# A change to a kernel

A Trainium2 kernel in Tile. Each change is traced through the code before it is run; then its result is given, and at the end why.

## The inputs

From the reference program:

~~~python
D_MODEL = 1024
BATCH = 1
SEQ = 2048
DEPTH = 1
MLSTM_HEADS = 4
MLSTM_HEAD_DIM = 128
MLSTM_WIDTH = MLSTM_HEADS * MLSTM_HEAD_DIM
MLSTM_CHUNK = 128
N_GATES = 4 * MLSTM_HEADS
MLA_HEADS = 4
QK_NOPE = 128
QK_ROPE = 64
V_HEAD = 128
Q_LORA = 256
KV_LORA = 128
MLA_WIDTH = MLA_HEADS * V_HEAD
Q_BLOCK = 128
ROPE_THETA = 10000.0
D_MIX = MLSTM_WIDTH + MLA_WIDTH
OFF_Q = 0
OFF_K = OFF_Q + MLSTM_WIDTH
OFF_V = OFF_K + MLSTM_WIDTH
OFF_O = OFF_V + MLSTM_WIDTH
OFF_G = OFF_O + MLSTM_WIDTH
OFF_CQ = OFF_G + N_GATES
OFF_CKV = OFF_CQ + Q_LORA
OFF_KR = OFF_CKV + KV_LORA
IN_COLS = OFF_KR + QK_ROPE
D_FF = 2816
CONV_WIDTH = 3
PLE_DIM = 256
EPS = 1e-6
kernel_name = 'hybrid_mlstm_mla_convffn_block'
_drawn_inputs = setup_inputs
def setup_inputs(seed: int = 0) -> dict:
    key = jax.random.key(seed)
    ks = jax.random.split(key, 24)
    f32 = jnp.float32
    def nrm(k, shape, scale):
        return jax.random.normal(k, shape, f32) * scale
    def gain(k, shape):
        return 1.0 + 0.02 * jax.random.normal(k, shape, f32)
    gate_i = nrm(ks[4], (DEPTH, 2, MLSTM_HEADS), 0.1)
    gate_f = jnp.linspace(3.0, 6.0, MLSTM_HEADS, dtype=f32) + nrm(ks[5], (DEPTH, 2, MLSTM_HEADS), 0.1)
    b_gates = jnp.stack([gate_i, gate_f], axis=2).reshape(DEPTH, N_GATES)
    return {
        'x': nrm(ks[0], (BATCH, SEQ, D_MODEL), 1.0),
        'p': nrm(ks[1], (DEPTH, BATCH, SEQ, PLE_DIM), 1.0),
        'ln_mix_g': gain(ks[2], (DEPTH, D_MODEL)),
        'w_in': nrm(ks[3], (DEPTH, D_MODEL, IN_COLS), D_MODEL ** -0.5),
        'b_gates': b_gates,
        'conv_qk_w': nrm(ks[6], (DEPTH, CONV_WIDTH, 2 * MLSTM_WIDTH), CONV_WIDTH ** -0.5),
        'conv_qk_b': nrm(ks[7], (DEPTH, 2 * MLSTM_WIDTH), 0.02),
        'mlstm_norm_g': gain(ks[8], (DEPTH, MLSTM_WIDTH)),
        'q_norm_g': gain(ks[9], (DEPTH, Q_LORA)),
        'w_uq': nrm(ks[10], (DEPTH, Q_LORA, MLA_HEADS * (QK_NOPE + QK_ROPE)), Q_LORA ** -0.5),
        'kv_norm_g': gain(ks[11], (DEPTH, KV_LORA)),
        'w_ukv': nrm(ks[12], (DEPTH, KV_LORA, MLA_HEADS * (QK_NOPE + V_HEAD)), KV_LORA ** -0.5),
        'w_out': nrm(ks[13], (DEPTH, D_MIX, D_MODEL), D_MIX ** -0.5),
        'ln_ffn_g': gain(ks[14], (DEPTH, D_MODEL)),
        'w_up': nrm(ks[15], (DEPTH, D_MODEL, 2 * D_FF), D_MODEL ** -0.5),
        'conv_ffn_w': nrm(ks[16], (DEPTH, CONV_WIDTH, 2 * D_FF), CONV_WIDTH ** -0.5),
        'conv_ffn_b': nrm(ks[17], (DEPTH, 2 * D_FF), 0.02),
        'w_down': nrm(ks[18], (DEPTH, D_FF, D_MODEL), D_FF ** -0.5),
        'ple_norm_g': gain(ks[19], (DEPTH, D_MODEL)),
        'w_ple_gate': nrm(ks[20], (DEPTH, D_MODEL, D_MODEL), D_MODEL ** -0.5),
        'w_ple_proj': nrm(ks[21], (DEPTH, PLE_DIM, D_MODEL), PLE_DIM ** -0.5),
        'ple_post_g': gain(ks[22], (DEPTH, D_MODEL)),
        'final_g': gain(ks[23], (D_MODEL,)),
    }
def setup_inputs(seed=0):
    import zlib
    import numpy as np
    out = dict(_drawn_inputs(seed))
    spreads = {}
    factors = {'ln_mix_g': 4.211,
     'conv_qk_b': 64.0,
     'mlstm_norm_g': 31.963,
     'q_norm_g': 8.0,
     'kv_norm_g': 8.0,
     'ln_ffn_g': 4.344,
     'conv_ffn_b': 4.432,
     'ple_norm_g': 64.0,
     'ple_post_g': 56.512,
     'final_g': 8.462}
    for name, (base, spread) in spreads.items():
        noise = np.random.default_rng([zlib.crc32(name.encode()), seed]).standard_normal(out[name].shape)
        drawn = base * np.exp(spread * noise) if base else spread * noise
        out[name] = __import__('jax').numpy.asarray(drawn.astype(out[name].dtype))
    for name, factor in factors.items():
        out[name] = (out[name] * factor).astype(out[name].dtype)
    return out
~~~

## The kernel

This version passes the check below. Parts that the changes do not touch are left out, as marked.

~~~python
from contextlib import ExitStack
import itertools
from itertools import chain
import concourse.bass as bass
import concourse.tile as tile
from concourse import mybir
from concourse.masks import make_identity
from concourse._compat import with_exitstack
F32 = mybir.dt.float32
F32R = mybir.dt.float32r
BF16 = mybir.dt.bfloat16
AF = mybir.ActivationFunctionType
# ... lines 13 to 16 left out
P = 128
S = 2048
D = 1024
KT = D // P
NT = S // P
NH = 4
W_IN_COLS = 2512
OFF_K = 512
OFF_V = 1024
OFF_O = 1536
OFF_R = 2048
NREST = W_IN_COLS - OFF_R
DFF = 2816
NC2 = DFF // P
# ... lines 31 to 37 stand in the diff
def pause(n):
    for _ in range(n):
        yield
def _f(ap):
    return ap.bitcast(F32)
def _rot(kind, idx):
    idx = list(idx)
# ... lines 45 to 48 left out
class Block:
    def __init__(self, ctx, tc, d):
# ... lines 51 to 54 left out
        self.cst = ctx.enter_context(tc.tile_pool(name="cst", bufs=1))
        self.sm1 = ctx.enter_context(tc.tile_pool(name="sm1", bufs=1))
# ... lines 57 to 59 left out
        self.ident = self.cst.tile([P, P], F32, name="ident")
        make_identity(nc, self.ident)
        self.nhalf = self.cst.tile([P, 8], F32, name="nhalf")
        nc.vector.memset(self.nhalf, -0.5)
        self.gt = self.cst.tile([P, 16, 16], F32, name="gt")
        self.raw, self.ops, self.p1tag = {}, {}, None
# ... lines 66 to 73 left out
        self.wo_d = dt([NH, P, D], F32, name="wo_d")
# ... lines 75 to 77 left out
        self.r_d = dt([S], F32, name="r_d")
# ... lines 79 to 88 left out
    def at(self, tag, shape, dt=F32, name=None):
        pool = {"x": self.px, "w": self.pw}.get(tag[0], self.place)
        return pool.tile(shape, dt, name=name or f"pl_{tag}", tag=tag)
    def stat(self, n, name):
        t = self.smp.tile([P, 1 if n == 1 else 8], F32, name=name, tag="c1" if n == 1 else "c8")
        return t[:, 0:n]
    def split(self, src, hi, lo, act=True, sub=None):
        nc = self.nc
        if act:
            nc.scalar.copy(hi, src)
        else:
            nc.vector.tensor_copy(hi, src)
        (sub or nc.vector).tensor_tensor(lo, src, _f(hi), op=ALU.subtract)
    def split_g(self, src, g, hi, lo):
        nc = self.nc
        nc.scalar.activation(hi, src, AF.Copy, scale=g)
        nc.vector.scalar_tensor_tensor(lo, src, g, _f(hi), op0=ALU.mult, op1=ALU.subtract)
    def mm3(self, out, lh, ll, rh, rl, first, last, more=False):
# ... lines 107 to 109 left out
        mm(out, lh, rh, start=False, stop=last)
    def rsq(self, ssq, n, inv, r=None):
        nc = self.nc
        t = self.stat(n, "rsm")
        nc.gpsimd.tensor_scalar(t, ssq, inv, EPS, op0=ALU.mult, op1=ALU.add)
        r = self.stat(n, "rsr") if r is None else r
        nc.gpsimd.tensor_tensor(r, t, self.nhalf[:, :n], op=ALU.pow)
        return r
    def row_bcast(self, tile_, ap, n):
        self.nc.sync.dma_start(tile_, ap.unsqueeze(0).broadcast_to([P, n]))
        return tile_
    def run(self, out):
# ... lines 122 to 126 left out
        pools(left, "left", ("sc", 4))
        pools(right, "right", ("tr", 2), ("pv", 1), ("ml", 1))
# ... lines 129 to 136 left out
        left.close()
    def bank(self, shape=None, name="bk"):
        return self.psc.tile(shape or [P, 512], F32, name=name, tag="sc")
    def tbank(self, shape=None, name="tb"):
        return self.ptr.tile(shape or [P, 4, P], F32, name=name, tag="tr")
    def in_proj(self):
# ... lines 143 to 148 stand in the diff
            x = xs.pop(st)
            for kt in range(KT):
                self.mm3(ps[:, :NREST], x[:, 0, kt], x[:, 1, kt], ws[kt][:, 0, :NREST], ws[kt][:, 1, :NREST],
                         kt == 0, kt == KT - 1)
            return ps
# ... lines 154 to 178 stand in the diff
                if kt % 2 == 0:
                    raws.append(self.at(f"w{8 + kt // 2}", [P, 2, 512], name="wraw"))
                xr.append(self.at(f"t{kt}", [P, 512], name="x_c"))
                if kt < 2:
                    nc.sync.dma_start(raws[0][:, kt, :NREST], w_in[0, :, kt, OFF_R:OFF_R + NREST])
                    if kt == 0:
                        nc.scalar.dma_start(gcol, d["g_turned"])
# ... lines 186 to 188 left out
            ps = [self.bank() for _ in range(4)]
            acc = self.at("u2", [P, 512], name="x_a")
            for kt in range(KT):
# ... lines 192 to 195 left out
                self.split_g(raws[kt // 2][:, kt % 2, :NREST], gcol[:, kt:kt + 1], w[:, 0, :NREST], w[:, 1, :NREST])
                self.split(xr[kt], x[:, 0], x[:, 1])
                ws.append(w)
                for n, (a, e) in enumerate(((0, 0), (1, 0), (0, 1))):
                    for st in range(4):
                        nc.tensor.matmul(ps[st][:, :NREST], x[:, a, st * P:(st + 1) * P], w[:, e, :NREST],
                                         start=kt == 0 and n == 0, stop=kt == KT - 1 and n == 2)
                if kt:
                    sq = self.at(f"u{kt % 2}", [P, 512], name="x_q")
                    nc.scalar.activation(sq, xr[kt], AF.Square)
                    tt(acc, acc, sq, op=ALU.add)
# ... lines 207 to 214 stand in the diff
            rs = self.at(f"t{st % 2}", [P, 448], name="rs")
            nc.scalar.activation(rs, ps[:, 16:NREST], AF.Copy, scale=rx)
            sc = self.at(next(srot), [P, 6, 32], name="sc6")
            nc.sync.dma_start(sc[:, 0:2], d["rope"][st * P:(st + 1) * P])
            nn = self.at(f"t{2 + st % 3}", [P, 512], name="nn")
            ssq = self.stat(2, "ssq2")
# ... lines 221 to 243 stand in the diff
        ones = self.cst.tile([P, 4], F32, name="ones")
        nc.vector.memset(ones, 1.0)
# ... lines 246 to 252 stand in the diff
        def vo_load(k):
            r = vraw[k] = self.at(f"x{(4, 5, 8, 9)[k]}", [P, 4, 512], name="vr")
            for i in range(2):
                kt = k + 4 * i
                nc.sync.dma_start(r[:, 2 * i:2 * i + 2].rearrange("p a b -> p (a b)"),
                                  d["w_in"][0, kt * P:(kt + 1) * P, OFF_V:OFF_V + 1024])
        def vo_place(n, k):
            x = self.OPX[n][k // 2]
            if x not in vplaces:
                vplaces[x] = self.at(f"x{x}", [P, 2, 2, SB], F32R, "op")
            vo[n][k] = vplaces[x][:, k % 2, 0], vplaces[x][:, k % 2, 1]
            return vo[n][k]
        def vo_sums():
            for k in range(4):
                r0, r1, r2, r3 = [vraw[k][:, i] for i in range(4)]
                g1, g2 = gcol[:, k:k + 1], gcol[:, k + 4:k + 5]
                nc.scalar.activation(r0, r0, AF.Copy, scale=g1)
                self.split(r0, *vo_place("B11", k))
                yield
                stt(r1, r1, g1, r0, op0=ALU.mult, op1=ALU.subtract)
                self.split(r1, *vo_place("T1", k))
                yield
                stt(r1, r3, g2, r1, op0=ALU.mult, op1=ALU.subtract)
                self.split(r1, *vo_place("T2", k))
                yield
                tt(r0, r1, r0, op=ALU.subtract)
                yield
        def vo_late():
# ... lines 281 to 294 stand in the diff
                yield
            for k in range(4):
                self.split_g(b22[k // 2][:, k % 2], gcol[:, k + 4:k + 5], *vo_place("B22", k))
                yield
        def load_pair(p):
            raw = []
            for e, tag in enumerate(("w12", "w13", "w0", "w1")[p % 2 * 2:p % 2 * 2 + 2]):
# ... lines 302 to 370 stand in the diff
            pass
        def prod(out, w, x, more=False):
            n = 0
            for a, lo in ((0, 0), (1, 0), (0, 1)):
                for k in range(4):
                    nc.tensor.matmul(out, w[a][:, k * P:(k + 1) * P], vo[x][k][lo], start=not more and n == 0,
                                     stop=n == 11, skip_group_check=more)
                    n += 1
        def values(st, ps):
            t = self.at(("t5", "w7")[st % 2], [P, 512], name="vo")
            nc.vector.tensor_scalar(t, ps, rcol[:, st:st + 1], None, op0=ALU.mult)
            nc.sync.dma_start(self.v_d[st], t)
        def opens(st, t):
            nc.scalar.activation(t, t, AF.Sigmoid, scale=rcol[:, st:st + 1])
            tt(t, t, go, op=ALU.mult)
            nc.sync.dma_start(self.o_d[st], t)
        def rest_y(s):
            prod(s.y, s.ops["A22"], "T4", True)
            values(2 * s.p + 1, s.y)
        def rest_z(s):
            prod(s.z, s.ops["S4"], "B22", True)
            tt(s.c12, s.c12, s.z, op=ALU.add)
            opens(2 * s.p, s.c12)
        xh, xl = [[None] * 2 for _ in range(4)], [[None] * 2 for _ in range(4)]
        qrot = _rot("w", (13, 3, 4))
        def load_qx(c, f):
            hi, lo = [self.at(f"x{4 * c + 2 * f + e}", [P, 4, 512], F32R, f"x{'hl'[e]}{c}{f}") for e in range(2)]
            xh[c][f], xl[c][f] = hi, lo
            for i in range(2):
                ks = slice(2 * i, 2 * i + 2)
                raw = self.at(next(qrot), [P, 2, 512], name="qxr")
                nc.sync.dma_start(raw, d["x_turned"][:, 4 * f + 2 * i:4 * f + 2 * i + 2, c * 512:(c + 1) * 512])
                self.split(raw, hi[:, ks], lo[:, ks])
        urot, wrot = _rot("u", (0, 1, 2)), _rot("w", (10, 11, 6, 9))
        def load_qk(j):
            raw = self.at("w12", [P, KT, P], name="wraw")
            nc.sync.dma_start(raw, d["w_in"][0, :, j * P:(j + 1) * P].rearrange("(k p) c -> p k c", p=P))
            out = []
            for f in range(2):
                w = self.at(next(wrot), [P, 4, 2, P], F32R, "wqk")
                for k in range(4):
                    kt = 4 * f + k
                    self.split_g(raw[:, kt], gcol[:, kt:kt + 1], w[:, k, 0], w[:, k, 1])
# ... lines 414 to 421 stand in the diff
            s.z = self.tbank([P, 512], name="voz")
            if p < 2:
                nc.tensor.matmul(s.y, s.ops["A11"][0][:, 0:P], vo["B11"][0][0], start=True, stop=True)
            prod(x, s.ops["A11"], "B11")
            nc.scalar.copy(s.y, x)
            if p == last:
                load_qx(0, 0)
            prod(s.z, s.ops["S1"], "T1")
            s.p5 = self.at(("t3", "t2")[p % 2], [P, SB], name="p5")
# ... lines 431 to 438 stand in the diff
            if p == last:
                load_qx(1, 1)
# ... lines 441 to 465 stand in the diff
        load_qx(2, 1)
        for _ in gates:
            pass
        self.npair = -1
        H = S // 2
        side = chain(self.absorb(), self.q_up())
# ... lines 472 to 478 stand in the diff
        def block(j, c, bank):
            ws, h = wqk[j], c // 2
            if (j, h) not in us:
                u = us[j, h] = self.at(next(urot), [P, H + 2], name="u")
                e = h * (H + 1)
                nc.vector.memset(u[:, e:e + 1], 0.0)
            ps = bank()
            for kt in range(KT):
                f, k = divmod(kt, 4)
                self.mm3(ps, ws[f][:, k, 0], ws[f][:, k, 1], xh[c][f][:, k, :], xl[c][f][:, k, :],
                         kt == 0, kt == KT - 1)
                if kt % 2 and kt < KT - 1:
# ... lines 491 to 501 left out
        def taps(j, c):
            t = self.at(next(trot), [P, 512], name="ct")
            uu, o = us[j, c // 2], (c % 2) * 512
            nc.scalar.activation(t, uu[:, o:o + 512], AF.Identity, bias=cwt[:, 3, j:j + 1], scale=cwt[:, 0, j:j + 1])
            for tap in (1, 2):
                nc.vector.scalar_tensor_tensor(t, uu[:, o + tap:o + tap + 512], cwt[:, tap, j:j + 1], t,
# ... lines 508 to 515 left out
        with self.tc.manual_schedule(engines={mybir.EngineType.PE}):
# ... lines 517 to 598 left out
    def split_kv(self, raws, quarters):
        for i in quarters:
# ... lines 601 to 608 left out
            for e in range(2):
                sl = slice((i % 2) * 1024 + e * 512, (i % 2) * 1024 + e * 512 + 512)
                self.split(raws[i % 2][:, e * 512:e * 512 + 512], hi[:, sl], lo[:, sl])
    def absorb(self):
# ... lines 613 to 616 left out
        uk, uv = [self.at(("t4", "t5")[i], [P, NH, P], name="ukvt") for i in range(2)]
        for i, t in enumerate((uk, uv)):
            nc.sync.dma_start(t, d["w_ukv_turned"][:, i])
        self.wqr = []
        for kt in range(2):
            r = self.at(("w13", "w4")[kt], [P, 768], name="wqr")
            nc.sync.dma_start(r, d["w_uq"][0, kt * P:(kt + 1) * P, :])
            self.wqr.append(r)
        def load(h):
            r = self.at("w8", [P, D], name="wor")
# ... lines 627 to 629 left out
        yield from pause(3)
        for kt in range(2):
            ps = self.gbank([P, NH, P])
            for h in range(NH):
                mm(ps[:, h], uq[:, h, kt * P:(kt + 1) * P], uk[:, h], start=True, stop=True)
            nc.scalar.copy(self.wqr[kt].rearrange("p (h c) -> p h c", h=NH)[:, :, 0:P], ps)
            yield
        for h in range(NH):
            wh, wl = [self.at(t, [P, D], F32R, "woa") for t in ("w5", "w7")]
            self.split(raw, wh, wl)
            if h + 1 < NH:
# ... lines 641 to 647 stand in the diff
                self.mm3(ps, us[:, 0], us[:, 1], wh[:, fs], wl[:, fs], True, True)
                o = self.at(("t6", "w2")[hf], [P, 512], name="woo")
                nc.scalar.copy(o, ps)
                nc.sync.dma_start(self.wo_d[h, :, fs], o)
            yield
    def q_up(self):
        nc, d = self.nc, self.d
        wq = []
        for kt in range(2):
            w = [self.at(("w3", "w5", "w7", "w2")[2 * kt + i], [P, 768], F32R, "wq") for i in range(2)]
            self.split(self.wqr[kt], w[0], w[1])
            wq.append(w)
        rw = lambda kt, i: wq[kt][i].rearrange("p (h c) -> p h c", h=NH)[:, :, P:192]
        def load(c):
            raw = self.at("t4", [P, 2, 256], name="qraw")
# ... lines 663 to 665 left out
        for _ in range(3):
            yield
        for c in range(8):
            sl = slice(c * 256, (c + 1) * 256)
            cc = self.at("w8", [P, 2, 2, 256], F32R, "cq")
            self.split(raw, cc[:, 0], cc[:, 1])
# ... lines 672 to 680 left out
            for t in range(2):
# ... lines 682 to 688 left out
                tt = self.at("t5", [P, 4, NH, 32], name="qtt")
# ... lines 690 to 698 left out
                for i in range(2):
                    h = 2 * t + i
                    ws = slice(h * 192, h * 192 + P)
# ... lines 702 to 716 left out
    def gates(self):
# ... lines 718 to 726 left out
        V = nc.vector
# ... lines 728 to 750 left out
        pt = pbank()
# ... lines 752 to 774 left out
        pt = self.pml.tile([P, 2, 16], F32, name="gps", tag="ml")
        nc.tensor.matmul(pt, sel, mg, start=True, stop=True)
        rr = self.sm1.tile([P, 2, 16], F32, name="rr")
# ... lines 778 to 784 left out
        pt = self.pml.tile([P, 16], F32, name="gps", tag="ml")
# ... lines 786 to 789 left out
        pt = pbank()
# ... lines 791 to 797 left out
        nc.scalar.activation(em, em, AF.Exp, scale=-1.0)
# ... lines 799 to 815 left out
        pt = pbank()
        nc.tensor.transpose(pt, sb, self.ident)
        V.tensor_copy(cols["s"], pt)
    def mlstm(self):
# ... lines 820 to 871 left out
        for c in range(NT):
# ... lines 873 to 878 left out
            rows = []
# ... lines 880 to 908 left out
            sc = mbank([P, NH, P])
# ... lines 910 to 914 left out
            cst = [cf, cb]
# ... lines 916 to 943 left out
            ssq = self.stat(4, "dsq")
# ... lines 945 to 957 left out
    def attend_begin(self):
# ... lines 959 to 995 left out
        def expo(s, kb):
            if kb % 2 == 0:
                s.pe = self.at(next(prot), [P, 2, 512], name="pe")
            nc.scalar.activation(s.pe[:, kb % 2], s.banks[kb], AF.Exp, bias=s.nm, scale=ASCALE,
                                 accum_out=s.rs[:, kb:kb + 1])
# ... lines 1001 to 1005 left out
        self.steps = load_q, split_q, score_bank, start, soft, expo
# ... lines 1007 to 1020 left out
    def attend(self, side):
# ... lines 1022 to 1036 left out
        def pv(w, half):
            h, pr, pts = w.h, w.pr, w.pts
            if half == 0:
                w.ps = self.ppv.tile([P, 2, 256], F32, name="ppv", tag="pv")
# ... lines 1041 to 1054 left out
        order = "s0 E1 . s1 E2 . . t0 . s2 . E3 . t1 . s3 . . X e0 t2 . . t3 V . .".split()
        ends = "E1 t0 . E2 t1 . E3 t2 . t3 V . . . . . . . . .".split()
        rate = SIDE / (len(seq) * order.count("."))
        due = [0.0]
# ... lines 1059 to 1064 left out
        def sums(half):
# ... lines 1066 to 1073 left out
        self.o, last, self.orot = o, len(seq) - 1, _rot("t", range(6))
        for i, (h, qt) in enumerate(seq):
# ... lines 1076 to 1081 left out
            if i == last - 1:
                late = self.split_ops(("T2", "B21", "T3", "T4", "B22"))
# ... lines 1084 to 1121 left out
        for _ in side:
# ... lines 1123 to 1125 left out
        for _ in late:
            pass
    def opening(self, o):
        o.load(-8)
        ops, prep = self.split_ops(("B11", "T1")), chain(self.prep_a(-8), self.prep_b(-8))
        next(ops)
        yield from pause(3)
        for n, _ in enumerate(ops):
# ... lines 1134 to 1139 left out
        for _ in prep:
# ... lines 1141 to 1159 left out
    def osums(self):
        tt = self.nc.vector.tensor_tensor
# ... lines 1162 to 1177 left out
        self.cw = []
# ... lines 1179 to 1183 left out
    def ffn_taps(self, bank):
# ... lines 1185 to 1188 left out
        for a, cw in enumerate(self.cw):
            pc = bank[:, a * P:a * P + nct]
# ... lines 1191 to 1198 left out
    NUP = 2 * NC2
# ... lines 1200 to 1202 left out
    def sums(self):
# ... lines 1204 to 1210 left out
        kt = 8 * g + k + i // 2 * self.BLOCKS[3 + g][2]
        return self.d["w_down"][0, kt * P:(kt + 1) * P, i % 2 * SB:i % 2 * SB + SB]
    def sum4(self, src, dst, k=0, gain=None):
# ... lines 1214 to 1221 left out
        tt = nc.vector.tensor_tensor
        tt(t1, b12, b11, op=ALU.subtract)
        if gain:
            stt = nc.vector.scalar_tensor_tensor
# ... lines 1226 to 1241 left out
        kt = k + i // 2 * 4
# ... lines 1243 to 1283 left out
        for _ in range(n):
# ... lines 1285 to 1287 left out
        (blk, n, k), raw, _ = self.loaded.pop(0)
# ... lines 1289 to 1319 left out
    def down_load(self, i):
        nc = self.nc
        g, pr = divmod(i - self.NUP, 8)
# ... lines 1323 to 1334 left out
    def down_out(self, i, which=(0, 1)):
        g, pr = divmod(i - self.NUP, 8)
# ... lines 1337 to 1343 left out
        self.npair = getattr(self, "npair", -1) + 1
# ... lines 1345 to 1354 left out
        for _ in chain(self.prep_a(i), self.prep_b(i)):
            pass
    def prep_a(self, i):
        nc = self.nc
        tt = nc.vector.tensor_tensor
# ... lines 1360 to 1366 left out
        ops = self.ops[i] = {}
# ... lines 1368 to 1386 left out
    def prep_b(self, i):
        nc = self.nc
        tt = nc.vector.tensor_tensor
        b = i // NC2 if 0 <= i < self.NUP else 0
        flat = lambda t: t.rearrange("p k c -> p (k c)")
        raw, ops = self.raw.pop(i), self.ops[i]
        sg = raw[3] if b else flat(raw[0])
        if not b:
            sv, n = flat(raw[1]), sg.shape[1]
            lo, hi = slice(0, n // 2), slice(n // 2, n)
            tt(sg[:, lo], sv[:, hi], sg[:, lo], op=ALU.subtract)
            tt(sg[:, hi], sg[:, hi], sg[:, lo], op=ALU.subtract)
            yield
        ops["S2"], ops["S4"] = self.up_pair(sg)
        if 0 <= i < NC2:
            nc.sync.dma_start(self.s_d[i, 1], sg)
        yield
    def stream(self, out):
        nc = self.nc
        tt = nc.vector.tensor_tensor
        add = lambda o, a, b: tt(o, a, b, op=ALU.add)
# ... lines 1408 to 1411 left out
        class Pair:
            pass
        def prod(out, w, x, more=False, cols=slice(0, SB)):
            wh, wl = w
            ops = self.xop[x]
            first, last = not more, len(ops) - 1
            for a, lo in ((wh, 0), (wl, 0), (wh, 1)):
                for k, parts in enumerate(ops):
                    nc.tensor.matmul(out, a[:, k * P:(k + 1) * P], parts[lo][:, cols], start=first,
                                     stop=lo == 1 and k == last, skip_group_check=more)
                    first = False
        def rest_y(s):
            prod(s.y, s.ops["A22"], "T4", True)
            if s.acc:
                add(s.o[1][:, L], s.o[1][:, L], s.y)
                if s.out:
                    first.done(s, 1)
                    return
                nc.sync.dma_start(self.h2_d[2 * s.pr + 1], s.o[1])
                if s.i >= gate.first - 8:
                    gate.factor(s.o[1], 2 * s.pr + 1)
            elif s.gate:
                gate.part(s, 1, 0, s.y)
            else:
                nc.scalar.copy(s.uv[:, 2:2 + SB], s.y)
        def rest_z(s):
            prod(s.z, s.ops["S4"], "B22", True)
            if s.acc:
                add(s.o[0][:, H], s.o[0][:, H], s.z)
                if s.out:
                    first.done(s, 0)
                    return
                nc.sync.dma_start(self.h2_d[2 * s.pr], s.o[0])
                if s.i >= gate.first - 8:
                    gate.factor(s.o[0], 2 * s.pr)
            elif s.gate:
                add(s.c12, s.c12, s.z)
                gate.part(s, 0, 1, s.c12)
            else:
                add(s.ug[:, 2 + SB:2 + 2 * SB], s.ug[:, 2 + SB:2 + 2 * SB], s.z)
# ... lines 1452 to 1489 left out
        prev, n = None, blocks[-1][0] + blocks[-1][1]
        sums, wsums = self.sums(), chain(*[self.wsums(g) for g in range(3)])
        steps = {**{c: sums for c in (6, 9, 12, 15)}, **{NC2 + c: wsums for c in range(4, 15)}}
# ... lines 1493 to 1497 left out
        for i in range(blocks[0][0], n):
# ... lines 1499 to 1504 left out
            def side(at):
                bank = prev.spare if at % 2 and prev else s.spare
# ... lines 1507 to 1601 left out
            prev = s
        ET = mybir.EngineType
        with self.tc.manual_schedule(engines={ET.PE, ET.DVE, ET.Activation}):
# ... lines 1605 to 1620 left out
class Out:
    def __init__(self, b):
        self.b, self.nc, self.d = b, b.nc, b.d
        self.rot, self.tiles, self.next, self.norm = _rot("", ("w11", "u2", "u0", "u1", "w7")), None, [], {}
        self.parts = {}
    def tile(self, i, e):
        return i + 8 + 4 * e if i < -4 else 2 * i + 16 + e
    def load(self, i):
        b = self.b
        raw, self.rb = [], []
        for e in range(2):
            c = self.tile(i, e)
            raw.append(b.at(("w12", "w13", "w0", "w1")[i % 2 * 2 + e], [P, KT, P], name="yr"))
            self.nc.sync.dma_start(raw[e], b.y_d[c])
            self.rb.append(b.row_bcast(b.at(f"t{6 + e}", [P, SB], name="rb"), b.ri_d[c].rearrange("h t -> (h t)"), SB))
        b.raw[i] = raw
    def scale(self, i, e):
        a = self.b.raw[i][e][:, 4:8].rearrange("p h t -> p (h t)")
        self.nc.vector.tensor_tensor(a, a, self.rb[e], op=ALU.mult)
    def load_x(self, i, e):
        c = self.tile(i, e)
        t = self.b.at(next(self.rot), [P, D], name="xt")
        self.nc.sync.dma_start(t, self.d["x"][0, c * P:(c + 1) * P, :])
        if e == 0:
            self.next = [t]
            self.tiles = self.tiles or self.next
        else:
            self.tiles.append(t)
    def done(self, s, e):
        b, nc, t = self.b, self.nc, s.o[e]
        nc.sync.dma_start(b.h1_d[self.tile(s.i, e)], t)
        ssq = b.stat(2, "nt_s")
        for f in range(2):
            nc.scalar.activation(b.at("s2", [P, SB], BF16, "junk"), t[:, f * SB:f * SB + SB], AF.Square,
                                 accum_out=ssq[:, f:f + 1])
        s1 = b.stat(1, "nt_t")
        nc.gpsimd.tensor_tensor(s1, ssq[:, 0:1], ssq[:, 1:2], op=ALU.add)
# ... lines 1658 to 1664 stand in the diff
        xo = b.at(f"t{4 + f if i > -5 else 2 * e + f}", [P, 4, P], name="nt_o")
        pt = bank.rearrange("p (k t) -> p k t", t=P)
        for j in range(4):
            kt = f * 4 + j
            nc.tensor.transpose(pt[:, j], t[:, kt * P:(kt + 1) * P], b.ident)
        if i > -5:
            nc.scalar.copy(xo, pt)
        else:
            for j in range(4):
                nc.scalar.activation(xo[:, j], pt[:, j], AF.Copy, scale=b.g2[0][:, f * 4 + j:f * 4 + j + 1])
            self.parts[f, e] = xo
        nc.sync.dma_start(b.x2_d[:, f * 4:f * 4 + 4, c * P:(c + 1) * P], xo)
    def sum(self, i, n):
        b, p = self.b, self.parts
        o, x, y = ((p[0, 1], p[0, 1], p[0, 0]), (p[1, 1], p[1, 1], p[0, 1]), (p[0, 0], p[1, 1], p[0, 0]),
                   (p[1, 0], p[1, 0], p[1, 1]))[n]
        self.nc.vector.tensor_tensor(o, x, y, op=ALU.subtract)
        self.nc.sync.dma_start(b.t_d[0, n, :, :, (i + 8) * P:(i + 9) * P], o)
    def beside(self, s, at, bank):
# ... lines 1684 to 1693 stand in the diff
            for n in ((0,), (1,), (2, 3))[at - 4]:
                self.sum(i - 2, n)
        if (i, at) == (-8, 1):
            self.load(-7)
        if i < 0 and at == 5:
            self.load_x(i, 1)
            (self.load if i < -2 else b.up_load)(i + 2)
        if i < -1 and at == 6:
            self.load_x(i + 1, 0)
        if i < 0 and at == 7:
            self.tiles = self.next
        if (i, at) == (-7, 7):
            b.load_taps()
        if (i, at) == (-5, 6):
            b.ffn_taps(bank)
class Gate:
    def __init__(self, b, out):
# ... lines 1711 to 1713 left out
        self.late = self.whole = None
        self.hrot, self.pjrot = _rot("", ("u0", "w1", "u1", "u2")), _rot("", ("w11", "t6", "t7"))
# ... lines 1716 to 1719 left out
    def prep_p(self, st):
        b = self.b
        pt = b.at(f"s{st % 2}", [P, 2, P], name="p_t")
        self.nc.sync.dma_start(pt, self.d["p_turned"][:, :, st * P:(st + 1) * P])
        ph = b.at(f"t{4 + st % 2}", [P, 2, 2, P], F32R, "ph")
        b.split(pt, ph[:, 0], ph[:, 1])
        return ph
    def load_weights(self):
        raw = self.raw = self.b.at("x3", [P, 2, D], name="pwr")
# ... lines 1729 to 1747 left out
        nc.scalar.activation(o, ps, AF.Square, accum_out=self.ssq[:, f:f + 1])
# ... lines 1749 to 1760 left out
    def factor(self, h, st):
        b = self.b
        ssq = b.stat(1, "nt_s")
        self.nc.scalar.activation(b.at("t6", [P, D], BF16, "junk"), h, AF.Square, accum_out=ssq)
        b.rsq(ssq, 1, 1.0 / D, self.rn[:, st:st + 1])
    def turn(self, i, e, f, ps):
        b, nc = self.b, self.nc
        if f == 0:
            self.raws.setdefault(i, []).append(b.at(f"w{12 + e}", [P, KT, P], name="gwr"))
        pt, h = ps.rearrange("p (k t) -> p k t", t=P), self.ha[2 * (i - self.first) + e]
        for j in range(4):
            kt = f * 4 + j
            nc.tensor.transpose(pt[:, j], h[:, kt * P:(kt + 1) * P], b.ident)
        nc.scalar.copy(self.raws[i][e][:, f * 4:f * 4 + 4], pt)
        if e and f:
            b.raw[i] = self.raws.pop(i)
    def load_pj(self):
        for st, f in itertools.islice(self.quarters, 1):
# ... lines 1779 to 1785 left out
    def part(self, s, e, f, c, final=True):
        b, nc = self.b, self.nc
        st = 2 * s.pr + e
# ... lines 1789 to 1791 left out
        nc.scalar.activation(g, c, AF.Sigmoid, scale=self.rn[:, st:st + 1])
# ... lines 1793 to 1800 left out
        self.late = s, e, f, h
# ... lines 1802 to 1821 left out
        st = 2 * s.pr + e
# ... lines 1823 to 1826 left out
    def last(self, s, cols, ps):
        b, nc = self.b, self.nc
        st, h, pj, c = NT - 1, s.h[1], self.pj[0][2], cols.start // (SB // 2)
# ... lines 1830 to 1844 left out
    def square_half(self, s, c):
        b, nc = self.b, self.nc
        cols = slice(c * SB // 2, (c + 1) * SB // 2)
        nc.scalar.activation(b.at("s2", [P, SB], BF16, "junk")[:, cols], s.h[1][:, cols], AF.Square, scale=1.0 / 32.0,
                             accum_out=s.ends[:, c:c + 1])
# ... lines 1850 to 1858 left out
        st, h = NT - 1, s.h[1]
# ... lines 1860 to 1920 left out
def kernel(**inputs):
# ... lines 1922 to 1929 left out
    turned = lambda a: _np.ascontiguousarray(a.T.reshape(-1, P, S).transpose(1, 0, 2))
# ... lines 1931 to 1946 left out
~~~

## The check

Each version is built for the chip and then run in the instruction-level simulator with its race detector on. The run must end, and the outputs must be finite and agree with the reference within bounds. A version can fail by a data race, a semaphore race, a deadlock, NaN or inf, wrong values, a read of memory that it has not written, or a refusal by the build. The simulator fills memory that was never written with NaN and refuses most reads of bytes that still belong to an earlier tile. Tile gives a tile its slot at its first write; tiles of one tag take their slots in the order in which the code first writes them, while other ready work may be reordered; a deadlock over slots is found when the kernel is built.

## Change 1, to the kernel above

~~~diff
--- before.py
+++ after.py
@@ -31,7 +31,7 @@
 PLE = 256
 EPS = 1e-6
 SB = 512
-LAG_T, LAG_R = 1, 2
+LAG_T = 1
 SIDE = 668
 KSCALE = 128.0 ** -0.5
 ASCALE = 192.0 ** -0.5
@@ -143,6 +143,7 @@
         nc, d = self.nc, self.d
         tt, stt = nc.vector.tensor_tensor, nc.vector.scalar_tensor_tensor
         rrot, trot, srot = _rot("w", (8, 9, 11)), _rot("t", (0, 1, 3, 2)), _rot("s", range(3))
+        urot = chain((f"{u}" for _ in range(5) for u in ("u0", "u1", "t7")), ("u0", "u1"))
         w_in = d["w_in"][0].rearrange("(a b p) c -> a p b c", b=2, p=P)
         def nat(st):
             ps = self.tbank([P, 512]) if st < 6 else self.bank()
@@ -154,25 +155,16 @@
         def load_x(st):
             t = xq[st] = self.at(next(rrot), [P, KT, P], name="x_t")
             nc.sync.dma_start(t, d["x_turned"][:, :, st * P:(st + 1) * P])
-        def inv_rms(st, parts):
-            n = len(parts)
-            ps = self.pml.tile([P, n, 4], F32, name="ssp", tag="ml")
-            for i, ops in enumerate(parts):
-                for k, p in enumerate(ops):
-                    nc.tensor.matmul(ps[:, i], p, ones, start=k == 0, stop=k == len(ops) - 1)
-            t = self.stat(n, "rsm")
-            nc.vector.tensor_scalar(t, ps[:, :, 0], 1.0 / D, EPS, op0=ALU.mult, op1=ALU.add)
-            nc.gpsimd.tensor_tensor(rcol[:, st:st + n], t, self.nhalf[:, :n], op=ALU.pow)
-        def ssq_x(st, x_t):
-            sq = self.at("u2" if st % 2 or st > 13 else "w10", [P, KT, P], name="x_sq")
-            nc.scalar.activation(sq, x_t, AF.Square)
-            ss = self.at("t7", [P, 4, P], name="x_ss")
-            tt(ss, sq[:, 0:4], sq[:, 4:8], op=ALU.add)
-            tt(ss[:, 0:2], ss[:, 0:2], ss[:, 2:4], op=ALU.add)
-            inv_rms(st, [(ss[:, 0], ss[:, 1])])
-        def split_x(st, x_t):
+        def load_rows(st):
+            t = rows[st] = self.at("u2" if st % 2 else "w10", [P, D], name="x_n")
+            nc.sync.dma_start(t, d["x"][0, st * P:(st + 1) * P, :])
+        def square(st):
+            t, ss = rows.pop(st), self.stat(1, "x_ss")
+            nc.scalar.activation(t, t, AF.Square, accum_out=ss)
+            self.rsq(ss, 1, 1.0 / D, rcol[:, st:st + 1])
+        def split_x(st):
             x = xs[st] = self.at(f"x{(12, 13, 14, 15, 12, 13, 14, 15, 10, 11, 14, 15)[st - 4]}", [P, 2, KT, P], F32R, "xs")
-            self.split(x_t, x[:, 0], x[:, 1])
+            self.split(xq.pop(st), x[:, 0], x[:, 1])
         def first_block():
             raws, xr = [], []
             for kt in range(KT):
@@ -207,8 +199,8 @@
                 else:
                     nc.scalar.activation(acc, xr[0], AF.Square)
             return ps, acc
-        def rest(st, ps):
-            rx = rcol[:, st:st + 1]
+        def rest(st):
+            ps, rx = done.pop(st), rcol[:, st:st + 1]
             for i, o in ((0, st), (8, NT - 1 - st)):
                 nc.vector.scalar_tensor_tensor(self.gt[:, i:i + 8, o], ps[:, i:i + 8], rx, bg[:, i:i + 8],
                                                op0=ALU.mult, op1=ALU.add)
@@ -221,23 +213,29 @@
             nc.scalar.activation(nn[:, 0:256], rs[:, 0:256], AF.Square, scale=1.0 / 16.0, accum_out=ssq[:, 0:1])
             nc.scalar.activation(nn[:, 256:384], rs[:, 256:384], AF.Square, accum_out=ssq[:, 1:2])
             nc.gpsimd.tensor_scalar(ssq[:, 1:2], ssq[:, 1:2], 1.0 / 128, None, op0=ALU.mult)
-            r = self.rsq(ssq, 2, 1.0)
-            nc.vector.scalar_tensor_tensor(nn[:, 0:256], rs[:, 0:256], r[:, 0:1], gn[:, 0:256], op0=ALU.mult, op1=ALU.mult)
-            nc.vector.scalar_tensor_tensor(nn[:, 256:384], rs[:, 256:384], r[:, 1:2], gn[:, 256:384], op0=ALU.mult, op1=ALU.mult)
+            part.append((st, rs, sc, nn, self.rsq(ssq, 2, 1.0)))
+        def normed():
+            st, rs, sc, nn, r = part.pop(0)
+            x12 = rs[:, 384:448].rearrange("p (a c) -> p a c", a=2)
+            for a in range(2):
+                tt(sc[:, 2 + 2 * a:4 + 2 * a], x12, sc[:, a:a + 1].broadcast_to([P, 2, 32]), op=ALU.mult)
+            tt(nn[:, 384:416], sc[:, 2], sc[:, 5], op=ALU.subtract)
+            tt(nn[:, 416:448], sc[:, 3], sc[:, 4], op=ALU.add)
+            nc.vector.tensor_copy(nn[:, 448:512], nn[:, 384:448])
+            stt(nn[:, 0:256], rs[:, 0:256], r[:, 0:1], gn[:, 0:256], op0=ALU.mult, op1=ALU.mult)
+            stt(nn[:, 256:384], rs[:, 256:384], r[:, 1:2], gn[:, 256:384], op0=ALU.mult, op1=ALU.mult)
             nc.sync.dma_start(self.vv_d[:, st], nn[:, 256:384])
-            turn, x12 = nc.gpsimd.tensor_tensor, rs[:, 384:448].rearrange("p (a c) -> p a c", a=2)
-            for a in range(2):
-                turn(sc[:, 2 + 2 * a:4 + 2 * a], x12, sc[:, a:a + 1].broadcast_to([P, 2, 32]), op=ALU.mult)
-            turn(nn[:, 384:416], sc[:, 2], sc[:, 5], op=ALU.subtract)
-            turn(nn[:, 416:448], sc[:, 3], sc[:, 4], op=ALU.add)
-            nc.gpsimd.tensor_copy(nn[:, 448:512], nn[:, 384:448])
-            return nn
-        def turn_rest(st, nn):
+            full.append((st, nn))
+        def turn_rest():
+            st, nn = full.pop(0)
             pt = self.ppv.tile([P, 4, P], F32, name="rtp", tag="pv")
             for j in range(4):
                 nc.tensor.transpose(pt[:, j, :], nn[:, j * P:(j + 1) * P], self.ident)
-            rt = self.at(f"u{st % 2}", [P, 4, P], name="rt")
-            nc.scalar.copy(rt, pt)
+            turned.append((st, pt))
+        def take_turned(act=False):
+            st, pt = turned.pop(0)
+            rt = self.at(next(urot), [P, 4, P], name="rt")
+            (nc.scalar.copy if act else nc.vector.tensor_copy)(rt, pt)
             nc.sync.dma_start(self.rest_d[:, :, st * P:(st + 1) * P], rt)
         gcol = self.cst.tile([P, KT], F32, name="gcol")
         rcol = self.cst.tile([P, NT], F32, name="rcol")
@@ -246,7 +244,7 @@
         warm = self.stat(1, "warm")
         nc.scalar.activation(warm, self.nhalf[:, 0:1], AF.Copy, scale=2.0)
         wp = self.pml.tile([P, P], F32, name="warm", tag="ml")
-        nq, xq, xs, done, ws = {}, {}, {}, {}, []
+        xq, xs, rows, done, ws, part, full, turned = {}, {}, {}, {}, [], [], [], []
         ET = mybir.EngineType
         vo = {n: [None] * 4 for n in self.OPX}
         vraw, vplaces = {}, {}
@@ -281,14 +279,15 @@
             for k in range(4):
                 self.split_g(vraw[k][:, 2], gcol[:, k + 4:k + 5], *vo_place("B21", k))
                 yield
+            for k in range(4):
+                self.split(vraw[k][:, 0], *vo_place("T3", k))
+                yield
             t4 = [self.at(f"w{12 + i}", [P, 2, SB], name="vt4") for i in range(2)]
             b22 = [self.at(("w11", "u2")[i], [P, 2, SB], name="vb22") for i in range(2)]
             for k in range(4):
-                r, t = vraw[k], t4[k // 2][:, k % 2]
                 kt = k + 4
                 nc.sync.dma_start(b22[k // 2][:, k % 2], d["w_in"][0, kt * P:(kt + 1) * P, OFF_O:OFF_O + 512])
-                self.split(r[:, 0], *vo_place("T3", k))
-                stt(t, r[:, 2], gcol[:, kt:kt + 1], r[:, 1], op0=ALU.mult, op1=ALU.subtract)
+                stt(t4[k // 2][:, k % 2], vraw[k][:, 2], gcol[:, kt:kt + 1], vraw[k][:, 1], op0=ALU.mult, op1=ALU.subtract)
                 yield
             for k in range(4):
                 self.split(t4[k // 2][:, k % 2], *vo_place("T4", k))
@@ -302,69 +301,72 @@
                 raw.append(self.at(tag, [P, KT, P], name="xr"))
                 nc.sync.dma_start(raw[e], d["x_turned"][:, :, (2 * p + e) * P:(2 * p + e + 1) * P])
             self.raw[VO + p] = raw
-        def finish(st):
-            if 0 <= st < NT:
-                nq[st] = rest(st, done.pop(st))
-            if 0 <= st - LAG_R < NT:
-                turn_rest(st - LAG_R, nq.pop(st - LAG_R))
-        with self.tc.manual_schedule(engines={ET.PE, ET.DVE, ET.Activation}):
+        def some(steps, n):
+            for _ in range(n):
+                next(steps)
+        order = {ET.PE, ET.DVE, ET.Activation}
+        VO, self.npair = 1000, 2
+        sums, late = vo_sums(), vo_late()
+        take = {4: (0,), 5: (1, 2), 6: (3,), 7: (4, 5), 8: (6,), 9: (7, 8), **{st: (st - 1,) for st in range(10, NT)}}
+        with self.tc.manual_schedule(engines=order):
             for _ in range(8):
                 nc.tensor.matmul(wp, self.ident, self.ident, start=True, stop=True)
             ps, acc = first_block()
-        done.update(enumerate(ps))
-        for st in (4, 5):
-            load_x(st)
-        gn = self.at("t5", [P, 384], name="gn")
-        self.row_bcast(gn[:, 0:256], d["q_norm_g"][0], 256)
-        self.row_bcast(gn[:, 256:384], d["kv_norm_g"][0], 128)
-        bg = self.row_bcast(self.cst.tile([P, 16], F32, name="bg"), d["b_gates"][0], 16)
-        for st in (4, 5):
-            split_x(st, xq[st])
-        with self.tc.manual_schedule(engines={ET.PE}):
-            done[4] = nat(4)
-            inv_rms(0, [(acc[:, st * P:(st + 1) * P],) for st in range(4)])
-        VO, self.npair = 1000, 2
-        sums, late = vo_sums(), vo_late()
-        prep = None
-        for st in range(4, NT):
-            if st + 2 < NT:
-                load_x(st + 2)
-            if st in (5, 7, 9, 11):
-                vo_load(st // 2 - 2)
-            if st == 12:
-                load_pair(0)
-            if st > 4:
+            done.update(enumerate(ps))
+            load_x(4)
+            load_x(5)
+            load_rows(4)
+            gn = self.at("t5", [P, 384], name="gn")
+            self.row_bcast(gn[:, 0:256], d["q_norm_g"][0], 256)
+            self.row_bcast(gn[:, 256:384], d["kv_norm_g"][0], 128)
+            bg = self.row_bcast(self.cst.tile([P, 16], F32, name="bg"), d["b_gates"][0], 16)
+            load_x(6)
+            split_x(4)
+            split_x(5)
+            ps = self.pml.tile([P, 4, 4], F32, name="ssp", tag="ml")
+            for st in range(4):
+                nc.tensor.matmul(ps[:, st], acc[:, st * P:(st + 1) * P], ones, start=True, stop=True)
+            t = self.stat(4, "rsm")
+            nc.vector.tensor_scalar(t, ps[:, :, 0], 1.0 / D, EPS, op0=ALU.mult, op1=ALU.add)
+            nc.gpsimd.tensor_tensor(rcol[:, 0:4], t, self.nhalf[:, :4], op=ALU.pow)
+            load_rows(5)
+            for st in range(4, NT):
+                if turned:
+                    take_turned()
+                if len(full) > 1:
+                    turn_rest()
                 done[st] = nat(st)
-            ssq_x(st, xq.pop(st))
-            if st + 2 < NT:
-                split_x(st + 2, xq[st + 2])
-            for i in ((0, 1), (2,), (3,), (4,), (5,))[st - 4] if st < 9 else (st - 3,):
-                finish(i)
-            for _ in range(2 * (st > 6)):
-                next(sums, None)
-            if st == 14:
-                prep = chain(self.prep_a(VO), self.prep_b(VO))
-            if st > 13:
-                for _ in range(2):
-                    next(late)
-                    next(prep)
-        for _ in chain(sums, prep):
-            pass
-        pr = self.pml.tile([NT, P], F32, name="rrp", tag="ml")
-        nc.tensor.transpose(pr, rcol, self.ident)
-        rr = self.at(next(srot), [NT, P], name="rr")
-        nc.vector.tensor_copy(rr, pr)
-        nc.sync.dma_start(self.r_d.rearrange("(t p) -> t p", p=P), rr)
-        for st in range(NT - 3, NT + 2):
-            finish(st)
-        load_pair(1)
-        cw = self.at(next(srot), [32, P], name="cw")
-        nc.sync.dma_start(cw[0:24], d["conv_qk_w"][0].rearrange("t (j p) -> (t j) p", p=P))
-        nc.sync.dma_start(cw[24:32], d["conv_qk_b"][0].rearrange("(j p) -> j p", p=P))
-        pc = self.tbank([P, 32])
-        nc.tensor.transpose(pc, cw, self.ident[:32, :32])
-        cwt = self.cst.tile([P, 4, 8], F32, name="cwt")
-        nc.vector.tensor_copy(cwt.rearrange("p a b -> p (a b)"), pc)
+                if st + 2 < NT:
+                    split_x(st + 2)
+                if st + 3 < NT:
+                    load_x(st + 3)
+                if turned:
+                    take_turned()
+                for _ in range(len(part)):
+                    normed()
+                for i in take[st]:
+                    rest(i)
+                square(st)
+                if st + 2 < NT:
+                    load_rows(st + 2)
+                if st in (4, 6, 8, 10):
+                    vo_load(st // 2 - 2)
+                some(sums, {6: 1, 7: 1, 9: 1, 15: 1}.get(st, 2 if st > 7 else 0))
+                if 10 < st < 15:
+                    some(late, 1)
+                if st == 11:
+                    load_pair(0)
+                if st == 14:
+                    prep = chain(self.prep_a(VO), self.prep_b(VO))
+                    some(prep, 1)
+                if st == 15:
+                    some(prep, 3)
+                if full:
+                    turn_rest()
+            load_pair(1)
+            cw = self.at(next(srot), [32, P], name="cw")
+            nc.sync.dma_start(cw[0:24], d["conv_qk_w"][0].rearrange("t (j p) -> (t j) p", p=P))
+            nc.sync.dma_start(cw[24:32], d["conv_qk_b"][0].rearrange("(j p) -> j p", p=P))
         go = self.row_bcast(self.at("t6", [P, 512], name="go"), d["mlstm_norm_g"][0], 512)
         gates = self.gates()
         class Pair:
@@ -414,8 +416,60 @@
                 out.append(w)
             return out
         us, wqk = {}, {}
-        prev, last = None, NT // 2 - 1
-        for p in range(NT // 2):
+        last = NT // 2 - 1
+        with self.tc.manual_schedule(engines=order):
+            s = Pair()
+            s.p, s.ops = 0, self.ops[VO]
+            x, s.y = [self.bank(name=f"vo{n}") for n in "xy"]
+            s.z = self.tbank([P, 512], name="voz")
+            nc.tensor.matmul(s.y, s.ops["A11"][0][:, 0:P], vo["B11"][0][0], start=True, stop=True)
+            prod(x, s.ops["A11"], "B11")
+            some(prep, 2)
+            self.ops.pop(VO)
+            take_turned(True)
+            rest(15)
+            normed()
+            turn_rest()
+            nc.scalar.copy(s.y, x)
+            some(late, 1)
+            take_turned(True)
+            prod(s.z, s.ops["S1"], "T1")
+            normed()
+            turn_rest()
+            some(late, 1)
+            pr = self.pml.tile([NT, P], F32, name="rrp", tag="ml")
+            nc.tensor.transpose(pr, rcol, self.ident)
+            s.p5 = self.at("t3", [P, SB], name="p5")
+            nc.scalar.copy(s.p5, s.z)
+            take_turned(True)
+            rr = self.at(next(srot), [NT, P], name="rr")
+            nc.vector.tensor_copy(rr, pr)
+            nc.sync.dma_start(self.r_d.rearrange("(t p) -> t p", p=P), rr)
+            prod(s.y, s.ops["S2"], "T2", True)
+            some(late, 2)
+            s.c12 = self.at("t0", [P, SB], name="c12")
+            nc.scalar.copy(s.c12, s.y)
+            turn_rest()
+            prod(x, s.ops["A12"], "B21", True)
+            take_turned(True)
+            pc = self.ppv.tile([P, 32], F32, name="rtp", tag="pv")
+            nc.tensor.transpose(pc, cw, self.ident[:32, :32])
+            prep = chain(self.prep_a(VO + 1), self.prep_b(VO + 1))
+            some(prep, 1)
+            values(0, x)
+            cwt = self.cst.tile([P, 4, 8], F32, name="cwt")
+            nc.vector.tensor_copy(cwt.rearrange("p a b -> p (a b)"), pc)
+            some(prep, 3)
+            prod(s.y, s.ops["S3"], "T3", True)
+            some(late, 2)
+            tt(s.p5, s.p5, s.y, op=ALU.add)
+            some(late, 4)
+            opens(1, s.p5)
+            some(late, 2)
+            some(prep, 2)
+            load_pair(2)
+        prev = s
+        for p in range(1, NT // 2):
             s = Pair()
             s.p, s.ops = p, self.ops.pop(VO + p)
             x, s.y = [self.bank(name=f"vo{n}") for n in "xy"]
@@ -431,8 +485,10 @@
             nc.scalar.copy(s.p5, s.z)
             if p == last:
                 load_qx(0, 1)
-            if prev:
-                rest_y(prev)
+            rest_y(prev)
+            if p == 1:
+                for _ in late:
+                    pass
             prod(s.y, s.ops["S2"], "T2", True)
             s.c12 = self.at(("t0", "t1")[p % 2], [P, SB], name="c12")
             nc.scalar.copy(s.c12, s.y)
@@ -441,25 +497,17 @@
                 wqk[0] = load_qk(0)
             else:
                 self.up_prep(VO + p + 1)
-            if 0 < p < last - 1:
+            if p < last - 1:
                 load_pair(p + 2)
-            if p == 0:
-                for _ in range(4):
-                    next(late)
             prod(x, s.ops["A12"], "B21", True)
             values(2 * p, x)
-            if prev:
-                rest_z(prev)
+            rest_z(prev)
             if p == last:
                 load_qx(3, 0)
-            if p == 0:
-                for _ in late:
-                    pass
-                load_pair(2)
             prod(s.y, s.ops["S3"], "T3", True)
             tt(s.p5, s.p5, s.y, op=ALU.add)
             opens(2 * p + 1, s.p5)
-            for _ in range(4 * (p > 0)):
+            for _ in range(4):
                 next(gates, None)
             prev = s
         load_qx(3, 1)
@@ -472,7 +520,7 @@
         rrow = [self.row_bcast(self.at(f"w{i}", [P, H], name="rrow"), self.r_d[i * H:(i + 1) * H], H) for i in range(2)]
         due, made = [-11.0], set()
         def pump():
-            due[0] += 1.12
+            due[0] += 1.16
             while due[0] >= 1:
                 next(side, None)
                 due[0] -= 1
@@ -641,7 +689,7 @@
                 raw = load(h + 1)
             us = self.at(f"s{h % 2}", [P, 2, P], F32R, "uvs")
             self.split(uv[:, h], us[:, 0], us[:, 1])
-            yield from pause(3 if h else 2)
+            yield from pause(4 if h else 2)
             for hf in range(2):
                 fs = slice(hf * 512, hf * 512 + 512)
                 ps = self.gbank()
@@ -1658,7 +1706,7 @@
         self.norm[s.i, e] = t, b.rsq(s1, 1, 1.0 / D)
     def scaled(self, i, e):
         t, r = self.norm[i, e]
-        self.nc.scalar.activation(t, t, AF.Copy, scale=r)
+        self.nc.gpsimd.tensor_scalar(t, t, r, None, op0=ALU.mult)
     def turn(self, i, e, f, bank):
         b, nc = self.b, self.nc
         t, c = self.norm[i, e][0], self.tile(i, e)
@@ -1684,10 +1732,8 @@
         b, i = self.b, s.i
         if i > 1:
             return
-        if at == 7 and -8 <= i - 1 < 0:
-            self.scaled(i - 1, 1)
-        if at == 1 and -8 <= i - 2 < 0:
-            self.scaled(i - 2, 0)
+        if at in (5, 7) and -8 <= i - 1 < 0:
+            self.scaled(i - 1, int(at == 5))
         if 0 < at < 5 and -8 <= i - 2 < 0:
             self.turn(i - 2, *((1, 0), (1, 1), (0, 0), (0, 1))[at - 1], bank)
         if -8 <= i - 2 < -4 and 3 < at < 7:
~~~

### Trace

1. Hunks in order.
- Constants: `LAG_R` is dropped.
- `urot` is added for tags u0, u1, t7.
- `inv_rms`/`ssq_x` become `load_rows`/`square` (tags w10, u2, column `rcol`). `split_x` pops `xq`.
- `rest` is cut into `rest`, `normed`, `turn_rest`, `take_turned` (tags t0-t4, s0-s2, bank pv).
- `vo_late` gets T3 as its own four steps.
- The loop runs under order on PE, DVE and ACT. Pair p=0 is written out, with `pc` moved to pv. The pair loop starts at 1.
- `pump` rate is 1.16 and one pause goes 3→4.
- `scaled` moves to the Pool engine and to places 5 and 7.

2. Does `some`, with its bare `next(steps)`, overrun a generator? `vo_sums` yields 4 × 4 = 16 times. Calls by st: 6:1, 7:1, 8:2, 9:1, 10 to 14: 2 each (10), 15:1. That is 16, with no StopIteration. Loads of `vraw[0..3]` fall at st 4, 6, 8, 10. First uses are step 1 (st 6), step 5 (st 9), step 9 (st 11) and step 13 (st 13), so every key exists.

3. `vo_late` yields 4 (B21) + 4 (T3) + 4 (t4) + 4 (T4) + 4 (B22) = 20. Four calls at st 11..14 do B21; k=3 needs `vraw[3]`, loaded at st 10. In p=0, 1+1+2 = 4 calls complete T3 before `prod(s.y, s.ops["S3"], "T3", True)`. Then 2+4+2 = 8 complete t4 and T4. At p=1 `rest_y(prev)` needs only T4, then `for _ in late` makes B22 before `rest_z(prev)`. Values: T3 reads `vraw[k][:, 0]`, last changed at sums step 4(k+1), all done by st 15. The t4 step still reads `vraw[k][:, 2]` and `[:, 1]`, which nothing alters.

4. `prep` is called 1+3+2 = 6 times for each of VO and VO+1. `prep_b` gives two yields here; `prep_a` would have to give four. Its yields are left out, but both uses agree on six. `s.ops` aliases the dictionary before `self.ops.pop(VO)`. Where `npair` is advanced is only partly visible (the function head is left out); its reset before pair use suggests `up_pair`.

5. The queues `part`, `full`, `turned`, by hand. st 4: rest 0. st 5: normed 0, rest 1 and 2, turn 0. st 6: take 0, normed 1 and 2, rest 3, turn 1. st 7: take 1, full=[2], normed 3, then `rest(4)`, `rest(5)`. nn of 5 is t{2+5%3}=t4, and nn of 2 is also t4, not yet transposed. Is this a cycle? The ACT write of nn 5 waits for PE's transposes of nn 2. On PE these follow nat(7), whose `xs` was split at st 5. They also need bank pv, freed by DVE in take 1 at the head of st 7, and `normed` of 2, done on DVE at st 6. None of those waits on ACT's later work. The wait resolves.

6. The same pattern returns at st 8 (nn 6 against nn 3, t2; pv freed by take 2), st 9 (nn 8 against 5; turn 4 and take 4 sit around nat(9)) and st 10 (nn 9 against 6). From st 11 on, the older tile is already turned. After st 15: part=[14], full=[13], turned=[12]. In p=0: take 12, rest 15, normed 14, turn 13, take 13, normed 15, turn 14, take 14, turn 15, take 15. All lists end empty. Takes number 16.

7. Slots of rs and sc: `rs` t{st%2} is reallocated only after `normed` has drained `part`; double trips (1,2), (4,5), (7,8) use different parity. `srot` gives rest 0..14, cw (s0), rest 15 (s1), rr (s2); the earlier owners 12, 13, 14 are each normed before. p5 on t3 follows turn 13, c12 on t0 follows normed 14, and `values(0, x)` on t5 follows the last `gn` read in normed 15.

8. Input tiles: `load_x(st + 3)` shares a place with st, split at trip st-2. Splits on x tags: 8→x12 at trip 6, after nat(4); 14→x14 at trip 12, after nat(10). `load_rows(st + 2)` follows `square(st)` on the same parity tag, and row 5 takes u2 after the matmuls that read `acc`. Row 14 in w10 is squared at st 14 before `prep` starts in that trip. `square` writes `t` over itself elementwise, with `accum_out` summing 1024 values, which is what `1.0 / D` expects.

9. B21 now starts at st 11. OPX is left out. The late `load_qx(3, 0)` (x12, x13) is issued just after B21's last product, pointing to those tags. Their last xs are 8 and 9, consumed by trip 9. On x10 the write would meet xs 12, so this rests on an inference.

10. PSUM: nat 6..9 reuse the four sc slots freed by rest 0 (st 4), 1, 2 (st 5), 3 (st 6). nat 10..15 need rest 6..11, each at an earlier trip. x and y of p=0 need rest 12 and 13; p=1 needs rest 14 and 15. tr holds nat 4 and 5, freed at st 7 before `s.z`. ml goes warm, ssp, rrp; pv goes to `pc` after the last take. Every access to pv and ml is by PE, DVE or ACT, as the Trainium skill's PSUM page requires.

11. Accumulation: p=0 keeps the opening matmul into `s.y`, and p=1 keeps it through `if p < 2`. ScalarE's copy leaves the bits alone, as the PSUM page says, so T2's matmuls add to the copied x. Same products and signs as before.

12. Raw tiles: t4 (w12, w13) is first written at late step 9, after all six prep steps of VO, and `load_pair(2)` comes after T4's sixteenth step. b22 on w11 and u2 follows x 15 and row 15. It lives until p=1, before `up_prep(VO + 2)`.

13. Can `rcol` be late? `rest(i)` runs at least one trip after `square(i)`; 0..3 come from the ssp column. The rrp transpose follows square 15. `rsq` puts results directly in the column.

14. `normed` on DVE: operands are SBUF fp32, and output slices 2..5 do not overlap slices 0, 1. The `scaled` operand is SBUF too, legal on Pool. `scaled(i-1, 1)` at 5 and `(i-1, 0)` at 7 need `norm` keys from `rest_y` and `rest_z` of the previous pair; those stream lines are left out. Both precede `turn` at places 1..4 of the next pair, and i=0 still covers tile -1. The extra yields in `absorb` meet a faster pump; the drain is left out.

15. Weighing: no visible fault. The riskiest new access is nn 5 on t4 while nn 2 awaits its transpose; `take_turned()` at the head of st 7, which frees pv, closes it. Residual risks are OPX, `prep_a`'s yield count and the position of place 7 against `rest_z`. Forecast: the version should pass.

Verdict before the run: it passes the check (chance of passing: 81 in 100).

### Result

The version passed the check. It also gave the right result on a Trainium2 chip.

## Why change 1 passed

A near version produced NaN or inf:

~~~text
NonfiniteError: rest_d_86 has 32768 nan elements, 50%
~~~

From that version to this one:

~~~diff
--- before.py
+++ after.py
@@ -450,5 +450,7 @@
             s.c12 = self.at("t0", [P, SB], name="c12")
             nc.scalar.copy(s.c12, s.y)
+            turn_rest()
             prod(x, s.ops["A12"], "B21", True)
+            take_turned(True)
             pc = self.ppv.tile([P, 32], F32, name="rtp", tag="pv")
             nc.tensor.transpose(pc, cw, self.ident[:32, :32])
~~~

The change splits `rest_d`'s old path into queues, so a tile is stored only after `rest`, `normed`, `turn_rest` and `take_turned` have each run for it. The easiest break is the tail. After trip `st` = 15 the loop has taken tiles 0 to 11 and leaves `part` = [14], `full` = [13], `turned` = [12].

The written-out pair 0 must therefore run one `rest`, two `normed`, three `turn_rest` and four `take_turned`. It does, ending with `turn_rest()` before `prod(x, s.ops["A12"], "B21", True)` and `take_turned(True)` after it. That makes 16 stores, one per block of 128 columns.

The near version lacks exactly those two lines. It ends with tile 15 in `full`, so the columns 1920 to 2047 of `rest_d` are never stored. Nothing in Python complains, because no list is popped empty.

Its message reports 32768 nan elements as 50%, so the span has 65536. That fits the size of `raw = self.at("t4", [P, 2, 256], name="qraw")` at c = 7: columns of tiles 14 and 15, with 128 · 2 · 128 = 32768 unwritten. The reader is likely this one; its load lines are left out and the message does not name it.

The deciding rule is the checker's: never-written memory holds NaN. The completeness count comes from the code.

The trace in hindsight. Step 6 decided it: it drained the queues by hand to "turn 15, take 15" and counted 16 takes. A recount gives 12 in the loop and 4 in pair 0.

Step 3 is false where it says of `vraw[k][:, 2]` and `[:, 1]` "which nothing alters". `vo_sums` rewrites `[:, 1]` twice per k, at its steps 4k+2 and 4k+3; this is harmless, since all 16 steps end by `st` = 15, before the first t4 step. Step 7 is too broad in saying that `rs` is reallocated only after `normed` has drained `part`: in pair 0 `rest(15)` runs while `part` still holds tile 14. That is harmless, since the `rs` of 15 goes to t1, whose earlier owner 13 was normed at `st` = 15, while the `rs` of 14 sits on t0.

Step 4 guessed the four yields of `prep_a` and where `npair` advances, step 9 inferred the OPX places, and step 14 rested on left-out stream lines and an unseen drain. The pass settles that none of these breaks this version, without revealing the unseen values.

To carry over. When a per-tile path is cut into software-pipelined queues with a hand-written tail, count puts and takes for every stage to the last tile and confirm all lists end empty, since a missing final drain leaves its DRAM block unwritten without any build error.
